# A change to a kernel

A Trainium2 kernel in raw Bass. Each change is traced through the code before it is run; then its result is given, and at the end why.

## The inputs

From the reference program:

~~~python
D_MODEL = 2048
BATCH = 1
SEQ = 256
DEPTH = 1
DEC_BATCH = 8
DEC_SEQ = 1
PAST_LEN = 1024
PAGE_SIZE = 128
A_HEADS = 8
A_DH = 128
A_W = A_HEADS * A_DH
MOBA_BLOCK = 256
MOBA_TOPK = 3
MOBA_Q_CHUNK = 32
T5_BUCKETS = 32
T5_MAX_DIST = 128
R_HEADS = 4
R_DK = 256
R_DV = 256
R_KW = R_HEADS * R_DK
R_VW = R_HEADS * R_DV
RET_CHUNK = 128
RET_ROPE_BASE = 10000.0
M_HEADS = 4
M_DH = 256
M_W = M_HEADS * M_DH
N_MEM = 256
D_FF = 5632
EPS = 1e-6
NEG_INF = -1e30
IN_SECTIONS = (A_W, A_W, A_W, R_KW, R_KW, R_VW, R_VW, M_W)
SPLIT_POINTS = tuple(int(s) for s in np.cumsum(IN_SECTIONS)[:-1])
IN_COLS = int(sum(IN_SECTIONS))
kernel_name = "hybrid_moba_retention_memory_decoder_step"
_drawn_inputs = setup_inputs
def setup_inputs(seed: int = 0) -> dict:
    key = jax.random.key(seed)
    ks = iter(jax.random.split(key, 48))
    n_pages = PAST_LEN // PAGE_SIZE
    used = DEC_BATCH * n_pages
    n_pool = used + used // 4
    def nrm(shape, scale):
        return jax.random.normal(next(ks), shape, jnp.float32) * scale
    def gain(shape):
        return 1.0 + nrm(shape, 0.05)
    page_table = jax.random.permutation(next(ks), n_pool)[:used].reshape(DEC_BATCH, n_pages).astype(jnp.int32)
    return {
        "x_prompt": nrm((BATCH, SEQ, D_MODEL), 1.0),
        "x_sample": nrm((DEC_BATCH, DEC_SEQ, D_MODEL), 1.0),
        "mem_prompt": nrm((BATCH, N_MEM, D_MODEL), 1.0),
        "cache_k": nrm((DEPTH, n_pool, PAGE_SIZE, A_HEADS, A_DH), 1.0),
        "cache_v": nrm((DEPTH, n_pool, PAGE_SIZE, A_HEADS, A_DH), 1.0),
        "cache_mem_k": nrm((DEPTH, DEC_BATCH, N_MEM, M_HEADS, M_DH), 1.0),
        "cache_mem_v": nrm((DEPTH, DEC_BATCH, N_MEM, M_HEADS, M_DH), 1.0),
        "state_ret": nrm((DEPTH, DEC_BATCH, R_HEADS, R_DK, R_DV), 0.1),
        "page_table": page_table,
        "t5_table": nrm((T5_BUCKETS, A_HEADS), 0.5),
        "ffn1_norm": gain((DEPTH, D_MODEL)),
        "ffn1_w1": nrm((DEPTH, D_MODEL, D_FF), D_MODEL ** -0.5),
        "ffn1_w3": nrm((DEPTH, D_MODEL, D_FF), D_MODEL ** -0.5),
        "ffn1_w2": nrm((DEPTH, D_FF, D_MODEL), D_FF ** -0.5),
        "mix_norm": gain((DEPTH, D_MODEL)),
        "mem_norm": gain((DEPTH, D_MODEL)),
        "w_in": nrm((DEPTH, D_MODEL, IN_COLS), D_MODEL ** -0.5),
        "w_mem_kv": nrm((DEPTH, D_MODEL, 2 * M_W), D_MODEL ** -0.5),
        "w_gate": nrm((DEPTH, D_MODEL, 3 * D_MODEL), D_MODEL ** -0.5),
        "b_gate": nrm((DEPTH, 3 * D_MODEL), 0.1),
        "w_br_moba": nrm((DEPTH, A_W, D_MODEL), A_W ** -0.5),
        "w_br_ret": nrm((DEPTH, R_VW, D_MODEL), R_VW ** -0.5),
        "w_br_mem": nrm((DEPTH, M_W, D_MODEL), M_W ** -0.5),
        "w_out": nrm((DEPTH, D_MODEL, D_MODEL), D_MODEL ** -0.5),
        "ffn2_norm": gain((DEPTH, D_MODEL)),
        "ffn2_w1": nrm((DEPTH, D_MODEL, D_FF), D_MODEL ** -0.5),
        "ffn2_w3": nrm((DEPTH, D_MODEL, D_FF), D_MODEL ** -0.5),
        "ffn2_w2": nrm((DEPTH, D_FF, D_MODEL), D_FF ** -0.5),
        "final_norm": gain((D_MODEL,)),
    }
def setup_inputs(seed=0):
    import zlib
    import numpy as np
    out = dict(_drawn_inputs(seed))
    spreads = {}
    factors = {'b_gate': 4.43, 'ffn2_norm': 3.003}
    for name, (base, spread) in spreads.items():
        noise = np.random.default_rng([zlib.crc32(name.encode()), seed]).standard_normal(out[name].shape)
        drawn = base * np.exp(spread * noise) if base else spread * noise
        out[name] = jnp.asarray(drawn.astype(out[name].dtype))
    for name, factor in factors.items():
        out[name] = (out[name] * factor).astype(out[name].dtype)
    return out
~~~

## The kernel

This version passes the check below. Parts that the changes do not touch are left out, as marked.

~~~python
import numpy as np
import concourse.bass as bass
import concourse.mybir as mybir
F32 = mybir.dt.float32
F32R = mybir.dt.float32r
I32 = mybir.dt.int32
ALU = mybir.AluOpType
ACT = mybir.ActivationFunctionType
AX = mybir.AxisListType
P = 128
D_MODEL, SEQ, DEC, PAST, PAGE = 2048, 256, 8, 1024, 128
A_HEADS, A_DH, MOBA_BLOCK, MOBA_TOPK, T5_BUCKETS, T5_MAX_DIST = 8, 128, 256, 3, 32, 128
# ... lines 13 to 17 left out
KT = D_MODEL // P
BT = BR_W // P
UK, UC = 8, 256
# ... lines 21 to 46 left out
def constants():
# ... lines 48 to 59 left out
    return {
        "ident": np.eye(P, dtype=np.float32),
# ... lines 62 to 68 left out
def build(nc, d, o, sem, PS, block):
    base = -(-nc.sbuf_base // 64) * 64
    def at(name, shape, offset, dt=F32):
        return nc.alloc_sbuf_tensor_at(name, [P, *shape], dt, offset=base + offset)
    ROWT = N * 4
    T8 = BT * ROWT
    A_X = 0
    A_H = A_X + KT * ROWT
    A_HID = A_H + 2 * KT * ROWT
    A_RAW = A_HID + 2 * HID * ROWT
    A_SPLIT = A_RAW + 4 * UK * UC * 4
    A_EV = A_SPLIT + 4 * UK * UC * 4
    A_SMALL = A_EV + 8 * ROWT
    A_MID = A_SMALL + 2656
# ... lines 83 to 88 left out
    D2 = D1 + 8192
    M_END = D2 + 4352
    assert M_END + 256 <= nc.sbuf_usable_end - base
    xT = at("xT", [KT, N], A_X)
    hH = at("hH", [KT, N], A_H, F32R)
    hL = at("hL", [KT, N], A_H + KT * ROWT, F32R)
    hidH = at("hidH", [HID, N], A_HID, F32R)
    hidL = at("hidL", [HID, N], A_HID + HID * ROWT, F32R)
    gH = at("gH", [KT, N], A_HID, F32R)
    gL = at("gL", [KT, N], A_HID + KT * ROWT, F32R)
    hid2H = at("hid2H", [HID, N], A_H, F32R)
    hid2L = at("hid2L", [HID, N], A_H + HID * ROWT, F32R)
    raw = at("raw", [4, UK, UC], A_RAW)
    splitH = at("splitH", [2, UK, UC], A_SPLIT, F32R)
    splitL = at("splitL", [2, UK, UC], A_SPLIT + 2 * UK * UC * 4, F32R)
    EV = at("EV", [8, N], A_EV)
    off = A_SMALL
    def small(name, shape, dt=F32):
        nonlocal off
        t = at(name, shape, off, dt)
        off += -(-int(np.prod(shape)) * 4 // 32) * 32
        assert off <= A_MID
        return t
    ident = small("ident_s", [P])
    ones = small("ones", [P])
    gT = small("gT", [P])
    A_RINV = off
    rinv = small("rinv", [N])
    bias0 = small("bias0", [A_HEADS])
    MX = small("MX", [2, 2, 2])
# ... lines 119 to 125 stand in the diff
    mtok = at("mtok", [2, D_MODEL], A_MID)
    xtok = at("xtok", [2, D_MODEL], A_MID + 16384)
    stok = at("stok", [D_MODEL], A_MID + 32768)
    diag = at("diag", [3, P], A_MID + 40960)
    tsum = at("tsum", [4, 8], A_MID + 40960 + 1536)
    rmem = at("rmem", [N_MEM], D2)
    junk = at("junk", [D_MODEL], A_EV)
    memH = at("memH", [KT, N_MEM], A_HID, F32R)
    memL = at("memL", [KT, N_MEM], A_HID + KT * N_MEM * 4, F32R)
    yT = at("yT", [KT, N], A_HID)
# ... lines 136 to 142 stand in the diff
    T5 = A_MID + 32768
    t5w = at("t5w", [A_HEADS], T5)
    bkp = at("bkp", [SEQ], T5 + 64)
    bkd = at("bkd", [PAST], T5 + 1088)
    t5row = at("t5row", [2 * SEQ], T5 + 5184)
    biasD0 = at("biasD0", [NPAGES * A_HEADS], T5 + 7232)
    ring = at("ring", [RING, BR_W], M_RING)
    normX = at("normX", [KT, N], M_RING)
    qB = at("qB", [2, BR_W], M_QB)
    qM = at("qM", [BR_W], D2)
    S_A = at("S_A", [DEC, NPAGES, A_HEADS], M_S)
    S_M = at("S_M", [DEC, 2, M_HEADS], M_END)
    own = at("own", [BT, DEC], A_RINV)
    vaS = at("vaS", [BT, DEC], A_RINV + 256)
    ptab = at("ptab", [DEC * NPAGES], A_RINV + 512, I32)
    grS = at("grS", [BT, DEC], A_RINV + 768)
    qaT = at("qaT", [BT, N], D0)
    rows_qa = at("rows_qa", [BR_W], D0 + T8)
    cosT = at("cosT", [N], A_EV + 4 * ROWT)
    sinT = at("sinT", [N], A_EV + 5 * ROWT)
    kdecay = at("kdecay_s", [R_HEADS, 2], D2 + 3 * ROWT)
    krT = at("krT", [BT, N], H1)
    vrT = at("vrT", [BT, N], H2)
    qrT = at("qrT", [BT, N], H0)
    grT = at("grT", [BT, N], H3)
    krTok = at("krTok", [2, BR_W], A_X)
    vrTok = at("vrTok", [2, BR_W], A_X + 8192)
    rows_vr = at("rows_vr", [BR_W], D0)
    st = at("st", [2, 2, R_DV], D0 + 4096)
    decay = at("decay_s", [R_HEADS, SEQ + P], D1)
# ... lines 173 to 178 left out
    vB = at("vB", [2, BR_W], A_EV)
# ... lines 180 to 187 left out
    rowsS = at("rowsS", [BR_W], D2)
    rows_va = at("rows_va", [BR_W], D0)
    accT = at("accT", [KT, N], A_X)
# ... lines 191 to 196 left out
    orow = at("orow", [2, 2, P], A_EV + 4 * ROWT)
# ... lines 198 to 202 left out
    bias = at("bias", [2, 2, SEQ], D2)
    biasD = at("biasD", [NPAGES, A_HEADS], D2 + 4096)
    gateA = at("gateA", [KT, N], H2)
    mgH = at("mgH", [KT, N], H2, F32R)
    mgL = at("mgL", [KT, N], M_RING, F32R)
    def dec_tiles(kind, where, S, pages, heads):
        t = {"S": S, "L": at(f"{kind}_L", [DEC, pages, heads], where)}
        g = where + DEC * pages * heads * 4
        for k, n in enumerate(("mp", "mx", "se", "rd", "om", "eo", "t", "x1")):
# ... lines 212 to 221 left out
    DM = dec_tiles("M", D2, S_M, 2, M_HEADS)
    scratch = {n: nc.dram_tensor(f"scratch_{n}", list(s), F32, kind="Internal").ap() for n, s in {
        "t5": (A_HEADS, P, 2 * SEQ), "qa": (DEC, BR_W), "vr": (DEC, BR_W), "qm": (DEC, BR_W), "biasD": (P, NPAGES * A_HEADS),
        "mkT": (P, BT * N_MEM), "mv": (N_MEM, BR_W), "x": (P, KT * N), "qaT": (P, BT * N), "kaT": (P, BT * N),
# ... lines 226 to 233 left out
    gain_turned, gain_set, mem_turned, mem_hi, mem_lo = map(sem, (
        "gain_turned", "gain_set", "mem_turned", "mem_hi", "mem_lo"))
    tok_sq, tok_ms, tok_sqrt, tok_diag, tok_ps, tok_r = map(sem, (
        "tok_sq", "tok_ms", "tok_sqrt", "tok_diag", "tok_ps", "tok_r"))
    x_turned, x_copied, kv_turned, kv_out = map(sem, ("x_turned", "x_copied", "kv_turned", "kv_out"))
    y_made, y_turned, y_out, y_r, y_scaled, y_scaled2, y_sent = map(sem, (
        "y_made", "y_turned", "y_out", "y_r", "y_scaled", "y_scaled2", "y_sent"))
    dve_link = sem("dve_link")
    warm = at("warm", [8], D2 + 3 * ROWT + 64)
    gain2_in = sem("gain2_in")
    mem_in = [sem(f"mem_in{g}") for g in range(4)]
    x_in = [sem(f"x_in{g}") for g in range(3)]
    gain_in, ident_in, rot_in, kdecay_in, decay_in, t5_in, pt_in = map(sem, (
        "gain_in", "ident_in", "rot_in", "kdecay_in", "decay_in", "t5_in", "pt_in"))
# ... lines 248 to 275 left out
    def wait_count(eng, s, n):
        if not (isinstance(n, int) and n <= 0):
            eng.wait_ge(s, n)
# ... lines 279 to 311 left out
    def sp_wide(sp, B, W, col, steps=(0, 1)):
        for c in steps:
            for u in range(4):
                sp_wide_unit(sp, B, W, col, c, u)
    def sp_ffn(sp, B0, w1, w3, w2):
        B = B0
        for t0, n in FFN_BLOCKS:
            with sp.Fori(0, n // 4) as i:
                for c in range(2):
                    for u in range(4):
                        W = w1 if u < 2 else w3
# ... lines 323 to 339 left out
    def sp_mid_unit(sp, T):
        B, c, u, nk, _ = mid(T)
        col, rows = 512 * c + UC * (u // 2), slice((u % 2) * nk * P, (u % 2 + 1) * nk * P)
        if T < T_GATE:
            col += BR_W * IN_SECTION[IN_ORDER[T // 8]]
            W = d["w_in"]
        elif in_gates(T):
            name, section, _ = BRANCHES[(T - T_GATE) // 32]
            col = UC * ((T - T_GATE) % 32 // 4)
            if u < 2:
                W = d["w_gate"]
                col += section * D_MODEL
            else:
                W = d[name]
        elif T < T_PROJ:
            W = d["w_gate"]
            col += BR_W * ((T - T_PROJ) // 8 + 2)
        elif T < T_OUT:
            W = d["w_br_moba"]
            col += BR_W * ((T - T_PROJ) // 8)
        else:
            W = d["w_out"]
# ... lines 362 to 368 left out
    def act_split(act, B, c, u, nk=UK, gate=False):
# ... lines 370 to 373 left out
        nc.scalar.activation(splitH[:, s, tiles, :], raw[:, u, 0:nk, :], ACT.Copy).then_inc(hi_ready, 1)
# ... lines 375 to 402 left out
    def pe_unit(pe, B, c, u, rhs, tiles, n, start, stop, gate=False):
# ... lines 404 to 406 left out
        for m in range(2):
            out = PS[:, 2 * (u // 2) + m, 0:n]
            for j, k in enumerate(tiles):
# ... lines 410 to 459 left out
    def pe_ffn(pe, B0, which, first, sums):
        h, hid = FFN_H[which], FFN_HID[which]
        B, steps = B0, which * FFN_UPS
        for blk, (_, n) in enumerate(FFN_BLOCKS):
# ... lines 464 to 493 left out
    def pe_sums(pe, q):
        pe.wait_ge(sq_added, 6 * q + 6)
        pe.wait_ge(sq_ready, 8 * q + 8)
        for k in range(4):
            last = nc.tensor.matmul(PS[:, 4, 0:N], ones[:, :], EV[:, 6 + k, :] if k < 2 else squares(7)[:, k - 2, :],
# ... lines 499 to 553 left out
    def act_h_hi(act, g, p):
        hH = NORMED[g][0]
        for k in (2 * p, 2 * p + 1):
            last = nc.scalar.activation(hH[:, k, :], xT[:, k, :], ACT.Copy, scale=gT[:, g + k:g + k + 1])
        last.then_inc(h_hi, 1)
    def dve_h_lo(dve, q, g, p):
        hH, hL = NORMED[g]
        dve.wait_ge(h_hi, 8 * q + p + 1)
        for k in (2 * p, 2 * p + 1):
            last = nc.vector.scalar_tensor_tensor(hL[:, k, :], xT[:, k, :], gT[:, g + k:g + k + 1],
                                                  hH[:, k, :].bitcast(F32), ALU.mult, ALU.subtract)
        last.then_inc(h_ready, 1)
    def act_next_h(act, q, g, i):
        def evac(B, c, pr):
            act_h_pair(act, q - 1, g, 4 * i + 2 * c + pr, B, c, pr)
        return evac
    def dve_next_h(dve, q, g, i, add):
        def evac(B, c, pr):
            p = 4 * i + 2 * c + pr
            add(B, c, pr)
            if p:
                dve_h_lo(dve, q, g, p - 1)
                dve_add_squares(dve, q - 1, p - 1)
        return evac
    def act_y_pair(act, p, B, c, pr):
        act.wait_ge(pair_free[pr], 2 * B + c + 1)
        for k in (2 * p, 2 * p + 1):
            last = nc.scalar.activation(yT[:, k, :], xT[:, k, :], ACT.Copy, scale=gT[:, G_FINAL + k:G_FINAL + k + 1])
        last.then_inc(y_made, 1)
        act_squares(act, 2, p)
    def act_y_out(act, p):
# ... lines 585 to 591 stand in the diff
            dve_add_squares(dve, 2, 4 * i + 2 * c + pr - 1)
            add(B, c, pr)
        return evac
# ... lines 595 to 612 stand in the diff
        if not rest:
            pe.wait_ge(sq_added, 18)
        else:
            pe.wait_ge(sq_ready, 24)
        for k in range(2):
            sq = squares(7)[:, k, :] if rest else EV[:, 6 + k, :]
            for tt, (c0, n) in enumerate(((0, P), (P, P), (SEQ, DEC))):
                last = nc.tensor.matmul(PS[0:n, 4, tt:tt + 1], sq[:, c0:c0 + n], ones[:, 0:1],
                                        start=not rest and k == 0 and tt == 0, stop=rest and k == 1,
                                        skip_group_check=True)
        if rest:
# ... lines 624 to 631 stand in the diff
        B, ups, downs = B0, which * FFN_UPS, which * 8 * len(FFN_BLOCKS)
        on_act = split is act_split
        up = ffn_evac_act if on_act else lambda eng, up0, i: ffn_evac_dve(eng, up0, i, FFN_HID[which])
        for blk, (_, n) in enumerate(FFN_BLOCKS):
            if blk == 0:
                split_body(split, eng, B, up(eng, ups, 0), between=first)
            with eng.Fori(1 if blk == 0 else 0, n // 4) as i:
                split_body(split, eng, i + B, up(eng, ups, i))
            B += n // 4
            ups += n // 2
            for i in range(2):
                if blk < 2:
                    evac = nothing if on_act else down_evac_dve(eng, downs, i)
                else:
                    evac = last_evac(i, downs)
                split_body(split, eng, B + i, evac, last=which == 1 and blk == 2 and i == 1,
                           between=last_between(i) if blk == 2 and i == 1 else nothing)
            downs += 8
            B += 2
    def refine(link, y, m, t):
        link(nc.vector.tensor_tensor(t, y, y, ALU.mult))
        link(nc.vector.scalar_tensor_tensor(t, t, -0.5, m, ALU.mult, ALU.mult))
        link(nc.vector.scalar_tensor_tensor(y, t, 1.5, y, ALU.add, ALU.mult))
    def dve_mean(dve, q):
        dve.wait_ge(sq_used, q + 1)
        nc.vector.tensor_scalar(rs[:, :], PS[:, 4, 0:N], 1.0 / D_MODEL, EPS, ALU.mult, ALU.add).then_inc(ms_ready, 1)
    def act_root(act, q):
        act.wait_ge(ms_ready, q + 1)
        nc.scalar.activation(rt[:, :], rs[:, :], ACT.Sqrt).then_inc(sqrt_ready, 1)
    def dve_rinv(dve, link, q):
        dve.wait_ge(sqrt_ready, q + 1)
        link(nc.vector.reciprocal(rinv[:, :], rt[:, :]))
# ... lines 664 to 674 stand in the diff
                pe.wait_ge(gain_set, 1)
            for k in range(2):
                for tt in range(2):
                    last = nc.tensor.transpose(PS[:, j, k * N_MEM + tt * P:k * N_MEM + (tt + 1) * P],
                                               mtok[:, tt, (2 * j + k) * P:(2 * j + k + 1) * P], ident[:, :])
            last.then_inc(mem_turned, 1)
    def act_mem_hi(act, j):
        act.wait_ge(mem_turned, j + 1)
        for k in range(2):
            g = G_MEM + 2 * j + k
            last = nc.scalar.activation(memH[:, 2 * j + k, :], PS[:, j, k * N_MEM:(k + 1) * N_MEM], ACT.Copy,
                                        scale=gT[:, g:g + 1])
        last.then_inc(mem_hi, 1)
    def dve_mem_lo(dve, j):
        dve.wait_ge(mem_hi, j + 1)
        for k in range(2):
            g = G_MEM + 2 * j + k
            last = nc.vector.scalar_tensor_tensor(memL[:, 2 * j + k, :], PS[:, j, k * N_MEM:(k + 1) * N_MEM],
                                                  gT[:, g:g + 1], memH[:, 2 * j + k, :].bitcast(F32),
                                                  ALU.mult, ALU.subtract)
        last.then_inc(mem_lo, 1)
    def pe_mem_needed(pe, slot):
        if slot < 2:
            pe.wait_ge(mem_lo, 4 * (slot + 1))
    def pe_x_samples(pe):
        pe.wait_ge(x_in[2], 16)
        pe.wait_ge(mem_lo, 8)
        for k in range(KT):
            last = nc.tensor.transpose(PS[:, 4, k * DEC:(k + 1) * DEC], stok[0:DEC, k * P:(k + 1) * P],
                                       ident[0:DEC, 0:DEC])
        last.then_inc(x_turned, 1)
    def x_bank(j):
        return 5 + j % 3
    def pe_x_pair(pe, j):
        pe.wait_ge(x_in[j // 4], 16)
        if j >= 3:
            pe.wait_ge(x_copied, 1 + j - 2)
        for k in range(2):
            for tt in range(2):
                last = nc.tensor.transpose(PS[:, x_bank(j), k * SEQ + tt * P:k * SEQ + (tt + 1) * P],
                                           xtok[:, tt, (2 * j + k) * P:(2 * j + k + 1) * P], ident[:, :])
        last.then_inc(x_turned, 1)
    def act_x_samples(act):
        act.wait_ge(x_turned, 1)
        nc.scalar.activation(xT[:, :, SEQ:N], PS[:, 4, 0:KT * DEC].rearrange("p (a c) -> p a c", a=KT),
                             ACT.Copy).then_inc(x_copied, 1)
    def act_x_pair(act, j):
        act.wait_ge(x_turned, 2 + j)
        nc.scalar.activation(xT[:, 2 * j:2 * j + 2, 0:SEQ], PS[:, x_bank(j), :].rearrange("p (a c) -> p a c", a=2),
                             ACT.Copy).then_inc(x_copied, 1)
    def act_tok_squares(act, tok, rows, col, after):
        act.wait_ge(*after)
        nc.scalar.activation(junk[0:rows, :], tok, ACT.Square, accum_out=tsum[0:rows, 0, col:col + 1]).then_inc(tok_sq, 1)
        act.wait_ge(tok_sq, col + 1)
    def dve_tok_mean(dve, n, c0, c1):
        dve.wait_ge(tok_sq, c1)
        nc.vector.tensor_scalar(tsum[:, 1, c0:c1], tsum[:, 0, c0:c1], 1.0 / D_MODEL, EPS, ALU.mult,
                                ALU.add).then_inc(tok_ms, 1)
    def act_tok_root(act, n, c0, c1):
        act.wait_ge(tok_ms, n + 1)
        nc.scalar.activation(tsum[:, 2, c0:c1], tsum[:, 1, c0:c1], ACT.Sqrt).then_inc(tok_sqrt, 1)
    def dve_tok_diag(dve, link, n, c0, c1):
        dve.wait_ge(tok_sqrt, n + 1)
        if n:
            dve.wait_ge(tok_ps, n)
        link(nc.vector.reciprocal(tsum[:, 3, c0:c1], tsum[:, 2, c0:c1]))
        refine(link, tsum[:, 3, c0:c1], tsum[:, 1, c0:c1], tsum[:, 2, c0:c1])
        for col in range(c0, c1):
            last = nc.vector.tensor_scalar(diag[:, col - c0, :], ident[:, :], tsum[:, 3, col:col + 1], None, ALU.mult)
        last.then_inc(tok_diag, 1)
    def pe_tok_rows(pe, n, bank, widths):
        pe.wait_ge(tok_diag, n + 1)
        for a, width in enumerate(widths):
            last = nc.tensor.matmul(PS[:, bank, a * P:a * P + width], ones[0:width, :], diag[0:width, a, 0:width],
                                    start=a == 0, stop=True, skip_group_check=True)
        last.then_inc(tok_ps, 1)
    def dve_tok_rows(dve, n, bank, out, width):
        dve.wait_ge(tok_ps, n + 1)
        nc.vector.tensor_copy(out, PS[:, bank, 0:width]).then_inc(tok_r, 1)
        dve.wait_ge(tok_r, n + 1)
    def kv_group(q):
        return mkT0, mkTok, q % 2, q // 2
    def pe_kv_turn(pe, q):
# ... lines 758 to 763 stand in the diff
                                       ident[:, :])
        last.then_inc(kv_turned, 1)
    def act_kv_turn(act, q):
        _, dest, tt, g = kv_group(q)
        act.wait_ge(kv_turned, q + 1)
        nc.scalar.activation(dest[:, tt, g * 512:(g + 1) * 512], PS[:, 4 + q % 4, :], ACT.Copy).then_inc(kv_out, 1)
    def pe_start_between(pe):
        def between(slot):
# ... lines 772 to 777 stand in the diff
                for j in range(3):
                    pe_x_pair(pe, j)
            if slot == 4:
                for j in range(3, 6):
                    pe_x_pair(pe, j)
            if slot == 6:
                pe_x_pair(pe, 6)
                pe_x_pair(pe, 7)
            if slot == 7:
                pe.wait_ge(x_copied, 7)
                pe_tok_rows(pe, 1, 7, (P, P, DEC))
        return between
    def pe_t5(pe):
        pe.wait_ge(t5_in, 48)
        pe.wait_ge(kv_out, 4)
        nc.tensor.matmul(PS[0:A_HEADS, 5, 0:SEQ], t5w[0:T5_BUCKETS, :], bkp[0:T5_BUCKETS, :], start=True, stop=True)
        for g in range(NPAGES):
            nc.tensor.matmul(PS[:, 4, A_HEADS * g:A_HEADS * (g + 1)], bkd[0:T5_BUCKETS, g * P:(g + 1) * P],
                             t5w[0:T5_BUCKETS, :], start=True, stop=True)
        nc.tensor.matmul(PS[:, 4, 64:64 + A_HEADS], ones[0:1, :], t5w[0:1, :],
                         start=True, stop=True).then_inc(t5_ps, 1)
    def dve_t5(dve):
        dve.wait_ge(t5_ps, 1)
        nc.vector.memset(t5row[0:A_HEADS, SEQ:2 * SEQ], NEG_INF)
        nc.vector.tensor_copy(biasD0[:, :], PS[:, 4, 0:64])
        nc.vector.tensor_copy(bias0[:, :], PS[:, 4, 64:64 + A_HEADS])
        nc.vector.tensor_copy(t5row[0:A_HEADS, 0:SEQ], PS[0:A_HEADS, 5, 0:SEQ]).then_inc(t5_ready, 1)
    def pe_first_between(pe):
        def between(slot):
            if slot == 7:
                pe_t5(pe)
        return between
    def dve_first_between(dve):
        def between(slot):
            if slot == 7:
                dve_t5(dve)
        return between
# ... lines 815 to 820 stand in the diff
            if slot == 3:
                act.wait_ge(x_in[0], 16)
                act_tok_squares(act, xtok[:, 0, :], P, 2, (x_in[1], 16))
                act_tok_squares(act, xtok[:, 1, :], P, 3, (x_in[1], 16))
                act_tok_squares(act, stok[0:DEC, :], DEC, 4, (x_in[2], 16))
            if slot == 4:
                for j in range(3, 6):
                    act_x_pair(act, j)
                act_tok_root(act, 1, 2, 5)
            if slot == 5:
                act.wait_ge(x_copied, 4)
                for p in range(3):
                    act_h_hi(act, G_FFN1, p)
            if slot == 6:
                act_x_pair(act, 6)
                act_x_pair(act, 7)
                act.wait_ge(x_copied, 9)
                for p in range(3, 8):
                    act_h_hi(act, G_FFN1, p)
        return between
    def dve_start_between(dve, link):
        def between(slot):
            if slot == 0:
                dve_tok_rows(dve, 0, 4, rmem[:, :], N_MEM)
            if slot == 4:
                dve_tok_mean(dve, 1, 2, 5)
            if slot == 5:
                dve_tok_diag(dve, link, 1, 2, 5)
                for p in range(3):
                    dve_h_lo(dve, 0, G_FFN1, p)
            if slot == 6:
                for p in range(3, 8):
                    dve_h_lo(dve, 0, G_FFN1, p)
# ... lines 854 to 884 left out
    def act_norm_hi(act, g):
        act.wait_ge(norm_x, g + 1)
        nc.scalar.activation(gH[:, 4 * g:4 * g + 4, :], normX[:, 4 * g:4 * g + 4, :], ACT.Copy).then_inc(norm_hi, 1)
    def dve_norm_x(dve, g):
        for k in range(4 * g, 4 * g + 4):
            last = nc.vector.scalar_tensor_tensor(normX[:, k, :], xT[:, k, :], gT[:, G_MIX + k:G_MIX + k + 1],
# ... lines 891 to 908 left out
    def pe_turn(pe, name):
# ... lines 910 to 918 left out
        for k in range(4):
            if len(name) == 3:
                last = nc.tensor.transpose(PS[0:DEC, 6 + q % 2, k * P:(k + 1) * P], src[:, 4 * g + k, SEQ:N], ident[:, :])
            else:
                tt = int(name[2])
                last = nc.tensor.transpose(PS[:, 6 + q % 2, k * P:(k + 1) * P],
                                           src[:, 4 * g + k, tt * P:(tt + 1) * P], ident[:, :])
        last.then_inc(turned, 1)
    def act_turn(act, name):
        q, g = TURNS.index(name), int(name[-1])
        act.wait_ge(turned, q + 1)
        if len(name) == 3:
            nc.scalar.activation(TURN_ROW[name[:2]][0:DEC, g * 512:(g + 1) * 512], PS[0:DEC, 6 + q % 2, :],
                                 ACT.Copy).then_inc(turn_out, 1)
            return
        tt = int(name[2])
        if name[:2] == "kr":
            for h in (2 * g, 2 * g + 1):
                last = nc.scalar.activation(krTok[:, tt, h * R_DK:(h + 1) * R_DK],
                                            PS[:, 6 + q % 2, (h % 2) * R_DK:(h % 2 + 1) * R_DK], ACT.Copy,
                                            scale=kdecay[:, h, tt:tt + 1])
        else:
            last = nc.scalar.activation(TURN_TOK[name[:2]][:, tt, g * 512:(g + 1) * 512], PS[:, 6 + q % 2, :], ACT.Copy)
# ... lines 942 to 974 left out
    def copy_evac(act, T):
# ... lines 976 to 988 left out
        nc.scalar.activation(dst[:, 4 * c + 2 * pr:4 * c + 2 * pr + 2, :], pair(pr),
                             ACT.Silu if name == "gr" else ACT.Copy).then_inc(pair_free[pr], 1)
# ... lines 991 to 1024 left out
    def ret_squares(pe, h):
        pe.wait_ge(o_sq, h + 1)
        pe.wait_ge(s_out, h + 1)
        for et in range(2):
            last = nc.tensor.matmul(PS[:, 7, 0:SEQ], ones[:, :], sqR[:, h % 2, et, :], start=et == 0, stop=et == 1)
# ... lines 1030 to 1032 left out
    def act_ret_squares(act, h):
# ... lines 1034 to 1040 left out
        nc.scalar.activation(st[:, h % 2, :, :], two(PS[:, 7, :]), ACT.Copy).then_inc(s_out, 1)
    def act_ret_root(act, h):
        act.wait_ge(r_var, h + 1)
        wait_count(act, r_scaled, h - 1)
        nc.scalar.activation(rt[:, 0:SEQ], rs[:, 0:SEQ], ACT.Sqrt).then_inc(r_sqrt, 1)
    def act_ret_hi(act, h):
        act.wait_ge(r_scaled, h + 1)
        nc.scalar.activation(orH[:, 2 * h:2 * h + 2, 0:SEQ], retT[:, 2 * h:2 * h + 2, 0:SEQ], ACT.Copy).then_inc(r_hi, 1)
# ... lines 1049 to 1094 left out
    def act_chunk(act, i):
        k = i % CHUNKS
        act.wait_ge(s_in[k], 16 * (i // CHUNKS + 1))
        for h in range(2):
            last = nc.scalar.activation(chunk[k][:, h, :, :], chunk[k][:, h, :, :], ACT.Copy, scale=GAMMA[2 * (i % 2) + h])
# ... lines 1100 to 1136 left out
    def act_row_copy(act, n):
# ... lines 1138 to 1142 left out
        nc.scalar.activation(row_tile(n)[:, n % 2, :, :], two(PS[:, 4, 0:2 * P]), ACT.Copy).then_inc(row_sb, 1)
    def pe_row_turn(pe, n):
# ... lines 1145 to 1148 left out
        for et in range(2):
            last = nc.tensor.transpose(PS[:, turn_bank(n), et * P:(et + 1) * P], row_tile(n)[:, n % 2, et, :], ident[:, :])
# ... lines 1151 to 1162 left out
    def pe_samp(pe):
        pe.wait_ge(o_sq, R_HEADS + 1)
        for et in range(2):
            last = nc.tensor.matmul(PS[:, 5, 0:R_HEADS * DEC], ones[:, :], orS2[:, et:BT:2, :], start=et == 0, stop=et == 1)
# ... lines 1167 to 1170 left out
    def act_samp_root(act):
        act.wait_ge(r_var, R_HEADS + 1)
        nc.scalar.activation(RT_, RV, ACT.Sqrt).then_inc(r_sqrt, 1)
# ... lines 1174 to 1199 left out
    def uses():
# ... lines 1201 to 1206 left out
        for b, T in enumerate(MEM_AT):
# ... lines 1208 to 1216 left out
    PAGE_NO = {page: n for n, page in enumerate(PAGES)}
# ... lines 1218 to 1223 left out
    for j, (kind, b) in enumerate(QUERIES):
# ... lines 1225 to 1265 left out
        heads, S = (A_HEADS, S_A) if kind == "A" else (M_HEADS, S_M)
# ... lines 1267 to 1305 left out
    def att_turn(pe, K, h):
# ... lines 1307 to 1314 left out
        for it in range(2):
            for jt in range(K.keys(it) // P):
                last = nc.tensor.transpose(PS[:, 6, jt * SEQ + it * P:jt * SEQ + (it + 1) * P],
                                           sqb[:, q % 2, it, jt * P:(jt + 1) * P], ident[:, :])
# ... lines 1319 to 1373 left out
    def act_att_turn(act, K, h):
# ... lines 1375 to 1380 left out
        if K.causal:
            nc.scalar.activation(attb[:, q % 2, 0, :], PS[:, 6, 0:SEQ], ACT.Copy)
            last = nc.scalar.activation(attb[:, q % 2, 1, P:SEQ], PS[:, 6, SEQ + P:2 * SEQ], ACT.Copy)
        else:
            last = nc.scalar.activation(attb[:, q % 2, :, :], two(PS[:, 6, :]), ACT.Copy)
# ... lines 1386 to 1388 left out
    def act_att_hi(act, K, h):
        act.wait_ge(a_o, K.q0 + h + 1)
        nc.scalar.activation(K.oH[:, K.et * h:K.et * (h + 1), 0:SEQ], att_o(K, h), ACT.Copy).then_inc(a_hi, 1)
# ... lines 1392 to 1402 left out
    def pe_gate_sums(pe):
# ... lines 1404 to 1406 left out
        nc.tensor.matmul(PS[:, 5, 0:DEC * A_HEADS], ones[:, :], own[:, :, :].rearrange("p h b -> p (h b)"),
                         start=True, stop=True)
        nc.tensor.matmul(PS[:, 7, 0:DEC * NPAGES * A_HEADS], ones[:, :], S_A[:, :, :, :].rearrange("p b g h -> p (b g h)"),
# ... lines 1410 to 1435 left out
        S, L = t["S"], t["L"]
# ... lines 1437 to 1473 left out
        last = nc.scalar.activation(K.t["L"][:, :, :, :], K.t["L"][:, :, :, :], ACT.Exp)
# ... lines 1475 to 1483 left out
    def pe_prob_sums(pe, K):
        pe.wait_ge(d_sb, K.q + 1)
        nc.tensor.matmul(PS[:, sum_bank(K), 2 * P:2 * P + DEC * K.heads], ones[:, :],
# ... lines 1487 to 1529 left out
    def sigmoids(act, dst, t0, tile, section, pr):
        for m in range(2):
            g = G_BIAS + KT * section + tile + m
            last = nc.scalar.activation(dst[:, t0 + m, :], PS[:, 2 * pr + m, 0:N], ACT.Sigmoid, bias=gT[:, g:g + 1])
# ... lines 1534 to 1578 left out
    def last_proj_act(act, T):
        _, _, _, p, tiles = last_proj(T)
        act.wait_ge(merge_step, DEC + p + 1)
        nc.scalar.activation(mgH[:, tiles, :], accT[:, tiles, :], ACT.Copy).then_inc(mg_hi, 1)
# ... lines 1583 to 1686 left out
    def act_evac(act, T):
        if T >= T_OUT:
            B, c, u, _, _ = mid(T)
            act_h_pair(act, 1, G_FFN2, (T - T_OUT) // 2, B, c, u // 2)
# ... lines 1691 to 1698 left out
    def act_side(act, T, values):
# ... lines 1700 to 1724 left out
        if T == 42:
            act.wait_ge(pair_free[1], 2 * body_of("gr") + 2)
            nc.scalar.activation(grS[:, :, :], grT[:, :, SEQ:N], ACT.Copy)
        if T == 63:
            act.wait_ge(pair_free[1], 2 * body_of("va") + 2)
            nc.scalar.activation(vaS[:, :, :], vaT[:, :, SEQ:N], ACT.Copy)
# ... lines 1731 to 1747 left out
    def dve_evac(dve, T):
        if T >= T_OUT:
# ... lines 1750 to 1754 left out
            if p:
                dve_h_lo(dve, 2, G_FFN2, p - 1)
# ... lines 1757 to 1768 left out
    def dve_side(dve, link, T, keys, values):
# ... lines 1770 to 1847 left out
        if T == T_END - 1:
            dve_h_lo(dve, 2, G_FFN2, 7)
# ... lines 1850 to 1872 left out
    def pool_step(pool, T):
# ... lines 1874 to 1914 left out
            pool.dma_start(mkT[:, :, 0:N_MEM], scratch["mkT"].rearrange("p (a c) -> p a c", a=BT)).then_inc(mk_in, 16)
            pool.dma_start(o["v_prompt"].rearrange("(t p) c -> p t c", p=P), tokS[:, :, :]).then_inc(v_sent, 16)
            pool.dma_start(scratch["va"].rearrange("(t p) c -> p t c", p=P), tokS[:, :, :]).then_inc(v_sent, 16)
        if T == 82:
            pool_maxima(pool, DKM)
        if T == 89:
            pool.wait_ge(a_o, M_HEADS)
            pool.wait_ge(v_sent, 48)
            pool.dma_start(vaTok[:, :, :], scratch["va"].rearrange("(t p) c -> p t c", p=P)).then_inc(va_in, 16)
        if T == 101:
            pool.wait_ge(m_done, 1)
            pool.dma_start(biasD[:, :, :].rearrange("p g h -> p (g h)"), scratch["biasD"]).then_inc(biasD_in, 16)
            bias_rows(pool, 0)
            bias_rows(pool, 1)
        if T == 102:
            pool.wait_ge(unit_used, 8 * (B_GATE + 4))
            pool.wait_ge(qa_kept, 32)
            pool.wait_ge(k_sent, 48)
            pool.dma_start(qaR[:, :, :].rearrange("p a c -> p (a c)"), scratch["qaT"]).then_inc(qk_in, 16)
            pool.dma_start(kaR[:, :, :].rearrange("p a c -> p (a c)"), scratch["kaT"]).then_inc(qk_in, 16)
        if T == 107:
            pool_maxima(pool, DKA)
        for h in range(2, A_HEADS):
            if T == MOBA + 3 * (h - 1) + 6:
                pool.wait_ge(a_p, M_HEADS + h - 1)
                bias_rows(pool, h)
        for p in range(2):
            if T == T_PROJ + 14 + 8 * p:
                pool.wait_ge(x_kept, 16)
                pool.wait_ge(mg_lo, 4 * p + 4)
                pool.dma_start(xT[:, 8 * p:8 * p + 8, :].rearrange("p a c -> p (a c)"),
# ... lines 1946 to 1955 stand in the diff
            sp_mid_unit(sp, T)
            sp_side(sp, T)
        sp_ffn(sp, B_FFN2, d["ffn2_w1"], d["ffn2_w3"], d["ffn2_w2"])
        sp.wait_ge(y_scaled, 1)
        sp.dma_start(o["y_prompt"][0:P, :], ytok[:, 0, :]).then_inc(y_sent, 16)
        sp.wait_ge(y_scaled, 2)
        sp.dma_start(o["y_sample"], ystok[0:DEC, :]).then_inc(y_sent, 16)
        sp.wait_ge(y_sent, 48)
# ... lines 1964 to 1972 stand in the diff
        pool.dma_start(t5w[0:T5_BUCKETS, :], d["t5_table"]).then_inc(t5_in, 16)
        pool.dma_start(bkp[0:T5_BUCKETS, :], d["bucket_prompt"]).then_inc(t5_in, 16)
        pool.dma_start(bkd[0:T5_BUCKETS, :], d["bucket_decode"]).then_inc(t5_in, 16)
        pool.wait_ge(kv_out, 4)
        pool.wait_ge(pair_free[0], 4)
        pool.wait_ge(pair_free[1], 4)
        pool.dma_start(o["mem_k_prompt"].rearrange("(t p) c -> p t c", p=P), mkTok[:, :, :]).then_inc(stored, 16)
        pool.dma_start(o["mem_v_prompt"].rearrange("(t p) c -> p t c", p=P), mvTok0[:, :, :]).then_inc(stored, 16)
        pool.dma_start(scratch["mv"].rearrange("(t p) c -> p t c", p=P), mvTok0[:, :, :]).then_inc(stored, 16)
        pool.dma_start(scratch["mkT"], mkT0[:, :, :].rearrange("p a c -> p (a c)")).then_inc(stored, 16)
        pool.wait_ge(t5_ready, 1)
        pool.dma_start(scratch["t5row"], t5row[0:A_HEADS, :]).then_inc(t5_kept, 16)
        pool.wait_ge(t5_kept, 16)
        pool.dma_start(scratch["t5"], scratch["t5row"].unsqueeze(1).to_broadcast([A_HEADS, P, 2 * SEQ])
                       ).then_inc(stored, 16)
        pool.dma_start(scratch["biasD"], biasD0[:, :]).then_inc(stored, 16)
        pool.wait_ge(stored, 96)
        pool.dma_start(kdecay[:, :, :], d["kdecay"]).then_inc(kdecay_in, 16)
        pool.wait_ge(pair_free[0], 2 * B_IN)
        pool.wait_ge(pair_free[1], 2 * B_IN)
        pool.wait_ge(sq_used, 1)
        pool.dma_start(cosT[:, :], d["cos"]).then_inc(rot_in, 16)
        pool.dma_start(sinT[:, :], d["sin"]).then_inc(rot_in, 16)
        pool.dma_start(scratch["x"], xT[:, :, :].rearrange("p a c -> p (a c)")).then_inc(x_kept, 16)
        for T in range(T_END):
            pool_pages(pool, T)
            pool_step(pool, T)
        for p in range(2):
            pool.wait_ge(st_sent[p], 32)
            pool.wait_ge(x_back[p], 16)
        pool.wait_ge(k_sent, 48)
        pool.wait_ge(v_sent, 48)
    @block.tensor
    def _(pe):
        pe_start(pe)
        pe.wait_ge(ones_set, 2)
        pe_wide(pe, 0, (memH, memL), N_MEM, need=lambda slot: pe_mem_needed(pe, slot), between=pe_start_between(pe))
        pe_values(pe, 1, kv_turn_between(pe_kv_turn, pe, (3, 4, 5, 6)))
        pe_ffn(pe, B_FFN1, 0, pe_first_between(pe), nothing)
        values = 0
        for T in range(T_END):
            pe_mid_unit(pe, T)
            values = pe_side(pe, T, values)
        pe_ffn(pe, B_FFN2, 1, pe_last_sum(pe, 1), pe_y_between(pe))
        pe_y_sums(pe, False)
        pe_y(pe, 7)
# ... lines 2019 to 2034 stand in the diff
        act_split(act, 0, 0, 0)
        for j in range(4, 8):
            act_mem_hi(act, j)
        act_split(act, 0, 0, 1)
        for g in range(3):
            act.wait_ge(mem_in[g], 16)
        act_tok_squares(act, mtok[:, 0, :], P, 0, (mem_in[3], 16))
        act_tok_squares(act, mtok[:, 1, :], P, 1, (mem_in[3], 16))
        act_tok_root(act, 0, 0, 2)
        split_body(act_split, act, 0, nothing, between=act_start_between(act))
        split_body(act_split, act, 1, nothing, between=kv_turn_between(act_kv_turn, act, (3, 4, 5, 6)))
        split_ffn(act_split, act, B_FFN1, 0, nothing,
                  lambda i, downs: act_next_h(act, 1, G_MIX, i))
        values = 0
        for T in range(T_END):
            act_split(act, *mid(T + 2))
            if T % 2:
                act_evac(act, T)
            values = act_side(act, T, values)
        split_ffn(act_split, act, B_FFN2, 1, act_root_between(act, 1), lambda i, downs: act_y(act, i))
        act_y_out(act, 7)
        act.wait_ge(ms_ready, 3)
        nc.scalar.activation(ysum[:, 1, :], ysum[:, 0, :], ACT.Sqrt).then_inc(sqrt_ready, 1)
        act.wait_ge(y_out, 8)
        act.wait_ge(y_r, 1)
        nc.scalar.activation(ytok[:, 1, :], ytok[:, 1, :], ACT.Copy, scale=ysum[:, 2, 1:2]).then_inc(y_scaled2, 1)
        act.wait_ge(y_scaled2, 1)
        act.dma_start(o["y_prompt"][P:SEQ, :], ytok[:, 1, :]).then_inc(y_sent, 16)
        all_chunks_back(act, range(CHUNKS))
    @block.vector
    def _(dve):
# ... lines 2066 to 2076 left out
        split_ffn(dve_split, dve, B_FFN1, 0, dve_first_between(dve), lambda i, downs: dve_next_h(
            dve, 1, G_MIX, i, down_evac_dve(dve, downs, i)), lambda i: dve_last_lo_between(dve, 1, G_MIX))
# ... lines 2079 to 2094 left out
        dve.wait_ge(y_out, 8)
        nc.vector.tensor_scalar(ytok[:, 0, :], ytok[:, 0, :], ysum[:, 2, 0:1], None, ALU.mult).then_inc(y_scaled, 1)
        nc.vector.tensor_scalar(ystok[0:DEC, :], ystok[0:DEC, :], ysum[0:DEC, 2, 2:3], None, ALU.mult
                                ).then_inc(y_scaled, 1)
_INS = {
    "x_prompt": (SEQ, D_MODEL), "x_sample": (DEC, D_MODEL), "mem_prompt": (N_MEM, D_MODEL),
# ... lines 2101 to 2103 left out
    "ffn1_norm": (D_MODEL,), "ffn1_w1": (D_MODEL, D_FF), "ffn1_w3": (D_MODEL, D_FF), "ffn1_w2": (D_FF, D_MODEL),
    "mix_norm": (D_MODEL,), "mem_norm": (D_MODEL,), "w_in": (D_MODEL, 8 * BR_W), "w_mem_kv": (D_MODEL, 2 * BR_W),
    "w_gate": (D_MODEL, 3 * D_MODEL), "b_gate": (3 * D_MODEL,), "w_br_moba": (BR_W, D_MODEL),
    "w_br_ret": (BR_W, D_MODEL), "w_br_mem": (BR_W, D_MODEL), "w_out": (D_MODEL, D_MODEL),
    "ffn2_norm": (D_MODEL,), "ffn2_w1": (D_MODEL, D_FF), "ffn2_w3": (D_MODEL, D_FF), "ffn2_w2": (D_FF, D_MODEL),
    "final_norm": (D_MODEL,),
# ... lines 2110 to 2130 left out
        PS = ctx.enter_context(nc.psum_tensor("PS", [P, 8, 512], F32))
# ... lines 2132 to 2135 left out
~~~

## The check

Each version is built for the chip and then run in the instruction-level simulator with its race detector on. The run must end, and the outputs must be finite and agree with the reference within bounds. A version can fail by a data race, a semaphore race, a deadlock, NaN or inf, wrong values, a read of memory that it has not written, or a refusal by the build. The simulator fills memory that was never written with NaN and refuses most reads of bytes that still belong to an earlier tile.

## Change 1, to the kernel above

~~~diff
--- before.py
+++ after.py
@@ -119,7 +119,7 @@
     rs = at("rs", [N], D2)
     rt = at("rt", [N], D2 + ROWT)
     ry = at("ry", [N], D2 + 2 * ROWT)
-    G_FFN1, G_MIX, G_MEM, G_FFN2, G_FINAL, G_BIAS = 0, 16, 32, 48, 64, 80
+    G_FFN1, G_MIX, G_FFN2, G_FINAL, G_BIAS, G_MEM = 0, 16, 32, 48, 64, 112
     NORMED = {G_FFN1: (hH, hL), G_MIX: (hH, hL), G_FFN2: (gH, gL)}
     FFN_H = ((hH, hL), (gH, gL))
     FFN_HID = ((hidH, hidL), (hid2H, hid2L))
@@ -136,7 +136,8 @@
     ytok = at("ytok", [2, D_MODEL], A_MID)
     ystok = at("ystok", [D_MODEL], A_MID + 16384)
     ysum = at("ysum", [4, 4], A_MID + 24576)
-    grow = at("grow", [P], A_EV)
+    grow = at("grow", [P], D2 + ROWT)
+    growM = at("growM", [P], D2 + ROWT + 512)
     mkT0 = at("mkT0", [BT, N_MEM], A_MID)
     mkTok = at("mkTok", [2, BR_W], A_MID + 16384)
     mvTok0 = at("mvTok0", [2, BR_W], A_MID + 24576)
@@ -585,7 +586,7 @@
         act.wait_ge(y_turned, p + 1)
         nc.scalar.activation(ytok[:, :, 2 * p * P:2 * (p + 1) * P], PS[:, 5 + p % 2, :].rearrange(
             "p (a c) -> p a c", a=2), ACT.Copy)
-        nc.scalar.activation(ystok[0:DEC, 2 * p * P:2 * (p + 1) * P], PS[0:DEC, 7, 0:2 * P],
+        nc.scalar.activation(ystok[0:DEC, 2 * p * P:2 * (p + 1) * P], PS[0:DEC, 7, p % 2 * 2 * P:(p % 2 + 1) * 2 * P],
                              ACT.Copy).then_inc(y_out, 1)
     def dve_y_add(dve, add, i):
         def evac(B, c, pr):
@@ -595,18 +596,22 @@
     def act_y(act, i):
         def evac(B, c, pr):
             p = 4 * i + 2 * c + pr
+            if p == 0:
+                nc.scalar.activation(warm[:, 0:1], ones[:, 0:1], ACT.Sqrt)
+            if p == 7:
+                act_y_out(act, 6)
             act_y_pair(act, p, B, c, pr)
-            if p:
+            if 0 < p < 7:
                 act_y_out(act, p - 1)
         return evac
     def pe_y(pe, p):
         pe.wait_ge(y_made, p + 1)
-        wait_count(pe, y_out, p)
+        wait_count(pe, y_out, p - 1)
         for k in range(2):
             for tt in range(2):
                 nc.tensor.transpose(PS[:, 5 + p % 2, (2 * tt + k) * P:(2 * tt + k + 1) * P],
                                     yT[:, 2 * p + k, tt * P:(tt + 1) * P], ident[:, :])
-            last = nc.tensor.transpose(PS[0:DEC, 7, k * P:(k + 1) * P],
+            last = nc.tensor.transpose(PS[0:DEC, 7, (2 * (p % 2) + k) * P:(2 * (p % 2) + k + 1) * P],
                                        yT[:, 2 * p + k, SEQ:N], ident[:, :])
         last.then_inc(y_turned, 1)
     def pe_y_sums(pe, rest):
@@ -624,8 +629,10 @@
             last.then_inc(sq_used, 1)
     def pe_y_between(pe):
         def between(slot):
-            if slot % 2 and slot >= 3:
+            if slot % 2 and 3 <= slot < 15:
                 pe_y(pe, slot // 2 - 1)
+            if slot == 14:
+                pe_y(pe, 6)
         return between
     FFN_UPS = 2 * sum(n // 4 for _, n in FFN_BLOCKS)
     def split_ffn(split, eng, B0, which, first, last_evac, last_between=lambda i: nothing):
@@ -664,11 +671,9 @@
         refine(link, rinv[:, :], rs[:, :], rt[:, :])
     def pe_start(pe):
         pe.wait_ge(ident_in, 16)
+        pe.wait_ge(gain_in, 16)
+        nc.tensor.transpose(PS[:, 7, 0:KT], growM[0:KT, :], ident[0:KT, 0:KT]).then_inc(gain_turned, 1)
         for j in range(8):
-            if j == 2:
-                pe.wait_ge(gain_in, 32)
-                pe.wait_ge(gain2_in, 64)
-                nc.tensor.transpose(PS[:, 7, 0:P], grow[:, :], ident[:, :]).then_inc(gain_turned, 1)
             if j % 2 == 0:
                 pe.wait_ge(mem_in[j // 2], 16)
             if j == 7:
@@ -758,6 +763,7 @@
         src, _, tt, g = kv_group(q)
         pe.wait_ge(pair_free[1], g + 1)
         pe.wait_ge(x_copied, 9)
+        pe.wait_ge(gain_set, 2)
         pe.wait_ge(tok_r, 2)
         for k in range(4):
             last = nc.tensor.transpose(PS[:, 4 + q % 4, k * P:(k + 1) * P], src[:, 4 * g + k, tt * P:(tt + 1) * P],
@@ -772,6 +778,9 @@
             if slot == 1:
                 pe.wait_ge(mem_lo, 8)
                 pe_tok_rows(pe, 0, 4, (P, P))
+                pe.wait_ge(gain2_in, 80)
+                nc.tensor.transpose(PS[:, 4, 2 * P:2 * P + G_MEM], grow[0:G_MEM, :], ident[0:G_MEM, 0:G_MEM]
+                                    ).then_inc(gain_turned, 1)
             if slot == 2:
                 pe.wait_ge(tok_r, 1)
                 pe_x_samples(pe)
@@ -815,6 +824,9 @@
     def act_start_between(act):
         def between(slot):
             if slot == 2:
+                act.wait_ge(gain_turned, 2)
+                nc.scalar.activation(gT[:, 0:G_MEM], PS[:, 4, 2 * P:2 * P + G_MEM], ACT.Copy).then_inc(gain_set, 1)
+                act.wait_ge(gain_set, 2)
                 act_x_samples(act)
                 for j in range(3):
                     act_x_pair(act, j)
@@ -1946,10 +1958,14 @@
                                scratch["x"][:, 8 * p * N:8 * (p + 1) * N]).then_inc(x_back[p], 16)
     @block.sync
     def _(sp):
+        sp.dma_start(growM[0:KT, :], d["mem_norm"].rearrange("(k p) -> k p", p=P)).then_inc(gain_in, 16)
         sp.dma_start(ident[:, :], d["ident"]).then_inc(ident_in, 16)
-        for k, name in enumerate(("ffn1_norm", "mix_norm")):
-            sp.dma_start(grow[KT * k:KT * (k + 1), :], d[name].rearrange("(k p) -> k p", p=P)).then_inc(gain_in, 16)
-        sp_wide(sp, 0, d["w_mem_kv"], 0)
+        sp_wide(sp, 0, d["w_mem_kv"], 0, (0,))
+        x = d["x_prompt"].rearrange("(t p) c -> p t c", p=P)
+        for g in range(2):
+            sp.dma_start(xtok[:, :, 1024 * g:1024 * (g + 1)], x[:, :, 1024 * g:1024 * (g + 1)]).then_inc(x_in[g], 16)
+        sp.dma_start(stok[0:DEC, :], d["x_sample"]).then_inc(x_in[2], 16)
+        sp_wide(sp, 0, d["w_mem_kv"], 0, (1,))
         sp_values(sp, 1, d["w_mem_kv"], BR_W)
         sp_ffn(sp, B_FFN1, d["ffn1_w1"], d["ffn1_w3"], d["ffn1_w2"])
         for T in range(T_END):
@@ -1964,9 +1980,9 @@
     @block.gpsimd
     def _(pool):
         nc.gpsimd.memset(ones[:, :], 1.0).then_inc(ones_set, 1)
-        for k, name in ((2, "mem_norm"), (3, "ffn2_norm"), (4, "final_norm")):
+        for k, name in enumerate(("ffn1_norm", "mix_norm", "ffn2_norm", "final_norm")):
             pool.dma_start(grow[KT * k:KT * (k + 1), :], d[name].rearrange("(k p) -> k p", p=P)).then_inc(gain2_in, 16)
-        pool.dma_start(grow[G_BIAS:P, :], d["b_gate"].rearrange("(k p) -> k p", p=P)).then_inc(gain2_in, 16)
+        pool.dma_start(grow[G_BIAS:G_MEM, :], d["b_gate"].rearrange("(k p) -> k p", p=P)).then_inc(gain2_in, 16)
         nc.gpsimd.memset(tsum[:, :, :], 1.0).then_inc(ones_set, 1)
         pool.wait_ge(x_copied, 9)
         pool.wait_ge(tok_r, 2)
@@ -2019,16 +2035,13 @@
         pe_y_sums(pe, True)
     @block.scalar
     def _(act):
-        mem, x = (d[name].rearrange("(t p) c -> p t c", p=P) for name in ("mem_prompt", "x_prompt"))
+        mem = d["mem_prompt"].rearrange("(t p) c -> p t c", p=P)
         for g in range(4):
             act.dma_start(mtok[:, :, 512 * g:512 * (g + 1)], mem[:, :, 512 * g:512 * (g + 1)]).then_inc(mem_in[g], 16)
         act.wait_ge(ones_set, 2)
         nc.scalar.activation(warm[:, 0:1], ones[:, 0:1], ACT.Copy)
         act.wait_ge(gain_turned, 1)
-        for g in range(2):
-            act.dma_start(xtok[:, :, 1024 * g:1024 * (g + 1)], x[:, :, 1024 * g:1024 * (g + 1)]).then_inc(x_in[g], 16)
-        act.dma_start(stok[0:DEC, :], d["x_sample"]).then_inc(x_in[2], 16)
-        nc.scalar.activation(gT[:, :], PS[:, 7, 0:P], ACT.Copy).then_inc(gain_set, 1)
+        nc.scalar.activation(gT[:, G_MEM:P], PS[:, 7, 0:KT], ACT.Copy).then_inc(gain_set, 1)
         act.wait_ge(gain_set, 1)
         for j in range(4):
             act_mem_hi(act, j)
~~~

### Trace

1. The hunks in order.
- Gain columns: G_FFN2=32, G_FINAL=48, G_BIAS=64, G_MEM=112; `gT` columns move.
- `grow` goes from A_EV to D2+ROWT; the new `growM` is at D2+ROWT+512.
- `act_y_out`: sample rows are read from bank 7 at columns `p % 2 * 256`.
- `act_y`: a warm Sqrt at p=0, and at p=7 `act_y_out(6)` comes before the pair.
- `pe_y`: the wait drops to `y_out` p-1, and bank 7 is written in alternating halves.
- `pe_y_between`: `pe_y(6)` moves from slot 15 to slot 14.
- `pe_start`: `growM` is turned into bank 7 columns 0:16 before all j.
- `pe_kv_turn`: gains a wait for `gain_set` 2.
- PE slot 1: a second gain transpose into bank 4 columns 256:368.
- ACT slot 2: the second part of `gT` is copied from bank 4.
- SP: `growM` load, x loads between the c=0 and c=1 weights; Pool: five `grow` loads on `gain2_in`; ACT: x loads removed, first `gT` copy narrowed.

2. Gain indices. `b_gate` has 6144/128 = 48 rows, and `grow[G_BIAS:G_MEM]` is 64:112, also 48. The four names fill 0:16, 16:32, 32:48 and 48:64 in the order of the new constants. `growM` supplies 112:128. All 128 columns of `gT` are written, and `act_mem_hi` reads 112+2j+k, at most 127. This closes.

3. Placement. N = 264, so ROWT = 1056. `rmem` takes D2+0..1024, `grow` D2+1056..1568, `growM` D2+1568..2080, `ry` starts at 2112 and `warm` at 3232. `rt` (1056..2112) covers both gain rows. Could a root overwrite them early? The printed x norm of FFN1 uses `tsum`; `act_root` is on ACT, which has waited for `gain_turned` 2 by then. Bytes do not collide among the printed early users.

4. Counts. `gain_in` gets one DMA, 16, and PE waits for 16. `gain2_in` gets five, 80, and PE waits for 80. Only the full total is used, so mixed partial completions cannot satisfy either wait. `gain_turned` reaches 1 in `pe_start` and 2 in slot 1; `gain_set` reaches 1 and then 2, both on ACT.

5. First gains. PE waits for `ident_in` 16 and `gain_in` 16 and transposes `growM[0:KT, :]` with a 16x16 identity to 128 partitions by 16 columns. Both inputs are written by then. ACT copies after `gain_turned` 1 and waits for `gain_set` 1 before `act_mem_hi(act, 0)`. The memory transpose into bank 7 is j=7, which first runs `pe.wait_ge(gain_set, 1)`. Bank 7 is free of overlap.

6. Load order. SP issues four weight units, the x loads, then four more. `xtok` is at A_MID+16384, beyond `mtok`. The reuse of it as `mkTok` follows `x_copied` 9 and `tok_r` 2 in `pe_kv_turn`. The x loads need no wait, so no cycle is created with the slots of `raw`.

7. Slot 1 on PE:
`pe_tok_rows(pe, 0, 4, (P, P))` writes PS[:, 4, 0:256] and its last matmul raises `tok_ps` to 1. Next come `pe.wait_ge(gain2_in, 80)` and the transpose into `PS[:, 4, 2 * P:2 * P + G_MEM]`.
On VectorE in slot 0: `dve.wait_ge(tok_ps, n + 1)` with n=0, then `tensor_copy(out, PS[:, bank, 0:width])` from bank 4, columns 0:256, raising `tok_r` to 1.
Is the copy ordered with the transpose? The copy can start once `tok_ps` is 1. The transpose waits only for DMAs issued by Pool at the start, and PE does not wait for `tok_r` until slot 2. The columns 0:256 and 256:368 are disjoint, but both accesses use bank 4 on all four quadrants. The Trainium skill's PSUM page says that a TensorE write and a VectorE read on one bank and quadrant collide even at disjoint columns, and that guarding must be by bank. Nothing orders this pair.

8. Slot 2, the same bank. ACT waits for `gain_turned` 2 and reads PS[:, 4, 256:368]. PE waits for `tok_r` 1 and then, in `pe_x_samples`, for `x_in[2]` 16 and `mem_lo` 8, and writes PS[:, 4, 0:128]. No PE wait names `gain_set` 2 there; the new one sits later in `pe_kv_turn`. ACT's gain read and PE's sample transposes are therefore unordered in bank 4. ACT's read and the VectorE copy of step 7 are unordered too, since `gain_turned` 2 does not imply `tok_r` 1.

9. Bytes at that place. Could `x_samples` be read wrongly? ACT reads them after `x_turned` 1, from columns 0:128. Later kv transposes fill bank 4 after `x_copied` 9, which follows ACT's own `gain_set` 2. The transposes do not accumulate, so written bits harm nothing. Only the bank overlap remains.

10. The tail, p=0 and 1. `act_y_pair(1)` raises `y_made` to 2, then ACT runs `act_y_out(0)`, reading `PS[0:DEC, 7, 0:256]`. PE in `pe_y(1)` waits for `y_made` 2 and `y_out` 0, which is skipped, and writes `PS[0:DEC, 7, 256:512]`. Both touch quadrant 0 of bank 7 with no order between them. Banks 5 and 6 alternate and are safe: p=2 waits for `y_out` 1 before bank 5 is reused. In the middle, p=4 waits for `y_out` 3 while `act_y_out(3)` may still be reading bank 7. At p=7 the wait is 6 and `act_y_out(6)` may be reading columns 0:256 while PE writes 256:512.

11. Does the new tail order deadlock? At p=7, ACT waits for `y_turned` 7 from `pe_y(6)` in slot 14. That needs `y_made` 7 from evacuation 6, earlier on ACT, and `y_out` 5, from `act_y_out(4)` in evacuation 5. `pe_y(5)` in slot 13 supplies `y_turned` 6 for evacuation 6. No cycle follows; the exact place of evacuations in `split_body` is left out. Outputs run 0..5, 6, 7, each once.

12. Warm Sqrt: `warm[:, 0:1]` from `ones[:, 0:1]`, an ACT write to SBUF, legal, and its value is read by nobody printed. `warm` lies under `bias` (D2 to D2+4096), but attention is finished by the FFN2 tail.

13. Weighing. Gain values, counts, addresses and progress all hold. The faults are unordered accesses of two engines to one PSUM bank and quadrant: first bank 4 in slot 1 (the transpose against VectorE's copy), then bank 4 in slot 2, then bank 7 in the tail. All bytes are disjoint, so a detector judging by bytes alone would let them by; by bank, which the check's race class can include, the first is met early in the run. The forecast is a PSUM bank conflict, with real doubt left about the granularity of the detector.

Verdict before the run: it fails with a data race (chance of passing: 36 in 100).

### Result

The version failed with a data race.

~~~text
PsumBankConflict: PSUM bank conflict (core 0): DVE READ(PS) and the earlier PE WRITE(PS) both use PSUM bank 4, partitions 0-31, and nothing orders them: the earlier instruction is PE instruction #132 and engine DVE is only synchronized with PE instructions through #131.
Prior Instruction I-3708 :  PE Matmult wait:S[gain2_in]>=80 out=[dt.float32@PS_set+2304:[[4096, 128], [1, 112]]] in=[dt.float32@ident_s_63_set:[[128, 112], [1, 112]], dt.float32@grow_85_set:[[128, 112], [1, 128]]] start_tensor_calc=True stop_tensor_calc=True is_transpose=True tile_size=(128, 128) tile_position=(0, 0)  update:S[gain_turned]++1
Current Instruction I-22956 : DVE TensorCopy wait:S[tok_ps]>=1 out=[dt.float32@rmem_77_set:[[256, 128], [1, 256]]] in=[dt.float32@PS_set+2048:[[4096, 128], [1, 256]]]  update:S[tok_r]++1
~~~

## Trying a fix

Step 7 found this. PE's Matmult I-3708 is the slot 1 transpose of `grow` into bank 4 (offset 2304), and DVE's TensorCopy I-22956 is the copy to `rmem` from offset 2048, waiting only for `tok_ps` 1. Steps 8 and 10 name two siblings, also mended here.

~~~diff
--- before.py
+++ after.py
@@ -607,5 +607,5 @@
     def pe_y(pe, p):
         pe.wait_ge(y_made, p + 1)
-        wait_count(pe, y_out, p - 1)
+        wait_count(pe, y_out, p)
         for k in range(2):
             for tt in range(2):
@@ -780,8 +780,9 @@
                 pe_tok_rows(pe, 0, 4, (P, P))
                 pe.wait_ge(gain2_in, 80)
-                nc.tensor.transpose(PS[:, 4, 2 * P:2 * P + G_MEM], grow[0:G_MEM, :], ident[0:G_MEM, 0:G_MEM]
+                nc.tensor.transpose(PS[:, 5, 0:G_MEM], grow[0:G_MEM, :], ident[0:G_MEM, 0:G_MEM]
                                     ).then_inc(gain_turned, 1)
             if slot == 2:
                 pe.wait_ge(tok_r, 1)
+                pe.wait_ge(gain_set, 2)
                 pe_x_samples(pe)
                 for j in range(3):
@@ -824,8 +825,9 @@
     def act_start_between(act):
         def between(slot):
+            if slot == 0:
+                act.wait_ge(gain_turned, 2)
+                nc.scalar.activation(gT[:, 0:G_MEM], PS[:, 5, 0:G_MEM], ACT.Copy).then_inc(gain_set, 1)
+                act.wait_ge(gain_set, 2)
             if slot == 2:
-                act.wait_ge(gain_turned, 2)
-                nc.scalar.activation(gT[:, 0:G_MEM], PS[:, 4, 2 * P:2 * P + G_MEM], ACT.Copy).then_inc(gain_set, 1)
-                act.wait_ge(gain_set, 2)
                 act_x_samples(act)
                 for j in range(3):
~~~

Bank 5 is free after `mem_lo` 8 until `pe_x_pair(pe, 0)`, which now follows `gain_set` 2, so VectorE has bank 4 alone. ACT's copy moves to slot 0, likely safe because VectorE already waits there for PE's slot 1. In the tail, `y_out` p orders every bank 7 read before the next write. The risks are a cycle in the left-out `split_body` and a hidden fault elsewhere; both look smaller than the gain. Chance of passing: 83 in 100.

The patched version passed the check.

The run confirms the patched version, which was not run on a chip. The patch cures the fault: the gains pass through bank 5, read in ACT's slot 0, and each overlap of step 8 is gone. It gives up the tail's overlap through `y_out` p, so the alternating halves of bank 7 now buy nothing. The `gain_set` 2 wait could sit after `pe_x_samples`. The slot 0 move guessed at `split_body`; no hunk was tested alone.

## Why change 1 failed

Two engines must be kept apart by PSUM bank and quadrant, not by byte: the Trainium skill's PSUM page says so, and the check judges alike. Before the change PE put nothing in that bank between the row matmuls and its wait for `tok_r` 1; the gains went through bank 7, guarded by `gain_set` 1 at j=7. On a chip, that page measures `PSUM_COLLISION` for such a write and read overlapping in time, disjoint columns included.

The trace in hindsight. Step 7 decided it, naming the exact pair. One false step: step 10, "At p=7 the wait is 6 and `act_y_out(6)` may be reading". `pe_y(7)` also waits for `y_made` 8, raised by `act_y_pair(7)`, which ACT issues after `act_y_out(6)`; ACT is strict FIFO. The overlaps at p=1 and p=4 stand by the printed waits, and lean on the left-out `split_body` for the rest; no run reported them, and the patched version orders them by its wait for `y_out` p. Step 8's PE/ACT pair in bank 4 is also gone there; whether its ACT/VectorE pair could overlap leans on the left-out `split_body`, as does step 11 for the place of the evacuations. Step 6 leans on the left-out weight waits. The result settles step 13's doubt: the checker judges by bank.

To carry over. When a transpose is put into spare columns of a PSUM bank right after a matmul whose semaphore releases another engine's read, check that PE waits for that reader's semaphore first, or give the transpose another bank or other quadrants. Between two engines, disjoint columns give no protection within a bank and quadrant.
